# A change to a kernel

A Trainium2 kernel in Tile. Each change is traced through the code before it is run; then its result is given, and at the end why.

## The inputs

From the reference program:

~~~python
D_MODEL = 2048
BATCH = 1
SEQ = 256
DEPTH = 2
HEAD_DIM = 128
GRID_W = 64
BLOCK = 128
EPS = 1e-6
NEG_INF = -1e30
NA_HEADS = 8
NA_WIN_R = 8
NA_WIN_C = 16
GQ_HEADS = 8
GKV_HEADS = 2
ROPE_BASE = 10000.0
DIL_GROUPS = ((128, 1), (512, 4), (2048, 16))
DIL_HEADS_PER_GROUP = 4
DIL_HEADS = 12
ALIBI_MAX_EXP = 8.0
WA = NA_HEADS * HEAD_DIM
WB_Q = GQ_HEADS * HEAD_DIM
WB_KV = GKV_HEADS * HEAD_DIM
WC = DIL_HEADS * HEAD_DIM
WC_OUT = DIL_HEADS_PER_GROUP * HEAD_DIM
SPLIT_SIZES = (WA, WA, WA, WB_Q, WB_KV, WB_KV, WC, WC, WC, WA, WB_Q, WC_OUT, 3 * D_MODEL)
N_IN = WA * 4 + WB_Q * 2 + WB_KV * 2 + WC * 3 + WC_OUT + 3 * D_MODEL
kernel_name = "hybrid_gated_parallel_encoder"
_drawn_inputs = setup_inputs
def setup_inputs(seed: int = 0) -> dict:
    key = jax.random.key(seed)
    ks = jax.random.split(key, 12)
    f32 = jnp.float32
    return {
        "x": jax.random.normal(ks[0], (BATCH, SEQ, D_MODEL), f32),
        "pre_norm_g": 1.0 + 0.02 * jax.random.normal(ks[1], (DEPTH, D_MODEL), f32),
        "w_in": jax.random.normal(ks[2], (DEPTH, D_MODEL, N_IN), f32) * D_MODEL ** -0.5,
        "b_gate": 0.1 * jax.random.normal(ks[3], (DEPTH, 3 * D_MODEL), f32),
        "q_norm_g": 1.0 + 0.02 * jax.random.normal(ks[4], (DEPTH, HEAD_DIM), f32),
        "k_norm_g": 1.0 + 0.02 * jax.random.normal(ks[5], (DEPTH, HEAD_DIM), f32),
        "rpb": 0.1 * jax.random.normal(ks[6], (DEPTH, NA_HEADS, 2 * NA_WIN_R - 1, 2 * NA_WIN_C - 1), f32),
        "w_branch_a": jax.random.normal(ks[7], (DEPTH, WA, D_MODEL), f32) * WA ** -0.5,
        "w_branch_b": jax.random.normal(ks[8], (DEPTH, WB_Q, D_MODEL), f32) * WB_Q ** -0.5,
        "w_branch_c": jax.random.normal(ks[9], (DEPTH, WC_OUT, D_MODEL), f32) * WC_OUT ** -0.5,
        "w_out": jax.random.normal(ks[10], (DEPTH, D_MODEL, D_MODEL), f32) * D_MODEL ** -0.5,
        "post_norm_g": 1.0 + 0.02 * jax.random.normal(ks[11], (DEPTH, D_MODEL), f32),
    }
def setup_inputs(seed=0):
    import zlib
    import numpy as np
    out = dict(_drawn_inputs(seed))
    spreads = {}
    factors = {'q_norm_g': 8.0, 'k_norm_g': 8.0}
    for name, (base, spread) in spreads.items():
        noise = np.random.default_rng([zlib.crc32(name.encode()), seed]).standard_normal(out[name].shape)
        drawn = base * np.exp(spread * noise) if base else spread * noise
        out[name] = __import__('jax').numpy.asarray(drawn.astype(out[name].dtype))
    for name, factor in factors.items():
        out[name] = (out[name] * factor).astype(out[name].dtype)
    return out
~~~

## The kernel

This version passes the check below.

~~~python
from collections import deque
from contextlib import ExitStack
import numpy as np
import concourse.bass as bass
import concourse.tile as tile
from concourse import mybir
from concourse._compat import with_exitstack
F32 = mybir.dt.float32
FR = mybir.dt.float32r
BF16 = mybir.dt.bfloat16
I32 = mybir.dt.int32
AF = mybir.ActivationFunctionType
ALU = mybir.AluOpType
AX = mybir.AxisListType
PSUM = bass.MemoryType.PSUM
DEPTH, SEQ, DM, HD = 2, 256, 2048, 128
P = 128
GRID_W = 64
EPS = 1e-6
SCALE = HD ** -0.5
NEG = -1e30
WARM = 11
N_U = 46
LA_RAW, LA_HI, LA_LO = 6, 3, 2
LAG = 6
class Blk:
    def __init__(self, w, nk, stat, evac, pre=None):
        self.w, self.nk, self.stat, self.evac, self.pre = w, nk, stat, evac, pre
        self.nc = nk // 2
        self.lag = False
        self.far = False
        self.before = {}
        self.after = {}
    def at(self, when, key, f):
        getattr(self, when).setdefault(key, []).append(f)
@with_exitstack
def trunk(ctx, tc, x, xT, wpack, wbr_a, wbr_b, wbr_c, wout, pre_g, qk_g, bgate, post_g, abias,
          ident_d, rope_d, dist_d, x1, out):
    nc = tc.nc
    const = ctx.enter_context(tc.tile_pool(name="const", bufs=1))
    up = ctx.enter_context(tc.tile_pool(name="up", bufs=N_U))
    work = ctx.enter_context(tc.tile_pool(name="work", bufs=2))
    small = ctx.enter_context(tc.tile_pool(name="small", bufs=4))
    mm = ctx.enter_context(tc.tile_pool(name="mm", bufs=4, space=PSUM))
    aux = ctx.enter_context(tc.tile_pool(name="aux", bufs=1, space=PSUM))
    ctx.enter_context(tc.manual_schedule())
    def U(name, shape, dt=F32):
        return up.tile([P] + shape, dt, name=name, tag="u")
    def f32(ap):
        return ap.bitcast(F32)
    def pair(name, shape):
        return U(name + "h", shape, FR), U(name + "l", shape, FR)
    X = {}
    def load_x(l, nb):
        src = x if l == 0 else x1
        t = U("x", [2, 512])
        nc.sync.dma_start(out=t, in_=src[:, :, nb * 512:(nb + 1) * 512].rearrange("t p n -> p t n"))
        X[nb] = t
    gpre = const.tile([P, DEPTH * 16], F32, name="gpre")
    ident = const.tile([P, P], F32, name="ident")
    rope_c = const.tile([P, 2, 2, P], F32, name="rope_c")
    mhalf = const.tile([P, 8], F32, name="mhalf")
    nc.gpsimd.memset(mhalf, -0.5)
    nc.scalar.activation(mhalf[:, 0:1], mhalf[:, 0:1], AF.Copy)
    warm = U("warm", [2, 512], BF16)
    nc.vector.memset(warm, 0.0)
    wps = mm.tile([P, 512], F32, name="acc")
    for _ in range(WARM):
        nc.tensor.matmul(wps, lhsT=warm[:, 0, 0:P], rhs=warm[:, 1], start=True, stop=True)
    evq, light, heavy, active = deque(), deque(), deque(), []
    flow = dict(cool=0, hold=True, slot=0, split=9)
    def later(g):
        light.append((flow["slot"], g))
    def step(g):
        return next(g, "end") != "end"
    def slot():
        n = 2
        flow["slot"] += 1
        while evq and n and not flow["hold"]:
            if not step(evq[0]):
                evq.popleft()
            n -= 1
        for g in list(active):
            if not step(g):
                active.remove(g)
        if light and light[0][0] < flow["slot"]:
            g = light.popleft()[1]
            if step(g):
                active.append(g)
        elif heavy and not flow["cool"]:
            cool, g = heavy.popleft()
            flow["cool"] = cool
            if step(g):
                active.append(g)
        flow["cool"] = max(0, flow["cool"] - 1)
    def rsqrt(v, n):
        y = small.tile([P, n], F32, name="rs_y")
        nc.gpsimd.tensor_tensor(out=y, in0=v, in1=mhalf[:, :n], op=ALU.pow)
        return y
    def split(src, h, lo, scale=1.0):
        nc.scalar.activation(h, src, AF.Copy, scale=scale)
        if isinstance(scale, float) and scale == 1.0:
            nc.vector.tensor_tensor(out=lo, in0=src, in1=f32(h), op=ALU.subtract)
        else:
            nc.vector.scalar_tensor_tensor(lo, src, scale, f32(h), op0=ALU.mult, op1=ALU.subtract)
    def four_T(src):
        tp = aux.tile([P, 4, P], F32, name="tp", bufs=2)
        for j in range(4):
            nc.tensor.transpose(tp[:, j, :], src(j), ident)
        return tp
    def mm3(out_, lhs, rhs, first, last):
        (lh, ll), (rh, rl) = lhs, rhs
        nc.tensor.matmul(out_, lhsT=lh, rhs=rh, start=first, stop=False)
        nc.tensor.matmul(out_, lhsT=lh, rhs=rl, start=False, stop=False)
        nc.tensor.matmul(out_, lhsT=ll, rhs=rh, start=False, stop=last)
    stream = []
    st = dict(raw=0, hi=0, lo=0, done=-1)
    RAW, HI, LO = {}, {}, {}
    def emit_raw(i):
        b, kc = stream[i]
        if kc == 0 and b.pre:
            b.pre()
        t = U("raw", [2, 512])
        src = b.w[kc].rearrange("p (k n) -> p k n", k=2)
        if i < 2:
            for k in range(2):
                nc.sync.dma_start(out=t[:, k], in_=src[:, k])
        else:
            nc.sync.dma_start(out=t, in_=src)
        RAW[i] = t
    def emit_hi(i, ks=(slice(0, 2),)):
        HI[i] = U("wh", [2, 512], FR)
        for k in ks:
            nc.scalar.copy(HI[i][:, k], RAW[i][:, k])
    def emit_lo(i, ks=(slice(0, 2),)):
        LO[i] = U("wl", [2, 512], FR)
        for k in ks:
            nc.vector.tensor_tensor(out=LO[i][:, k], in0=RAW[i][:, k], in1=f32(HI[i][:, k]), op=ALU.subtract)
        del RAW[i]
    def ahead(i):
        n = len(stream)
        b = stream[i][0]
        la, room = (8, 13) if b.far else (0, 6)
        for key, la, room, f in (("raw", max(LA_RAW, la + 3), 99, emit_raw),
                                 ("hi", max(LA_HI, la + 1), room, emit_hi),
                                 ("lo", max(LA_LO, la), room - 1, emit_lo)):
            most = 9 if key == "raw" else flow["split"]
            while most and st[key] < min(i + 1 + la, n, st["done"] + 1 + room):
                f(st[key])
                st[key] += 1
                most -= 1
    def run_half(i, T, ps):
        b, kc = stream[i]
        wh, wl = HI[i], LO[i]
        c = slice(T * P, (T + 1) * P)
        for k in range(2):
            kt = kc * 2 + k
            h, lo, j = b.stat(kt)
            mm3(ps, (h[:, j, c], lo[:, j, c]), (wh[:, k], wl[:, k]), kt == 0, kt == b.nk - 1)
        if T == 1:
            del HI[i], LO[i]
            st["done"] = i
    prev = {}
    def layer(l):
        blocks = []
        HT, YT, MT, SZ = {}, {}, {}, {}
        S = {}
        QT, KT, V = {}, {}, {}
        before = dict(prev)
        def sq_step(nb, T):
            if "ss0" not in S:
                S["ss0"] = small.tile([P, 2, 4], F32, name="ss0", bufs=2)
            junk = work.tile([P, 512], F32, name="junk", bufs=1)
            nc.scalar.activation(junk, X[nb][:, T], AF.Square, accum_out=S["ss0"][:, T, nb:nb + 1])
        def stats():
            v = small.tile([P, 2], F32, name="v0")
            nc.vector.tensor_reduce(out=v, in_=S["ss0"], axis=AX.X, op=ALU.add)
            nc.vector.tensor_scalar(v, v, 1.0 / DM, EPS, op0=ALU.mult, op1=ALU.add)
            y = rsqrt(v, 2)
            r = small.tile([P, 4, 2], F32, name="rsx", bufs=2)
            nc.vector.tensor_copy(r[:, 0], y)
            nc.vector.tensor_scalar(r[:, 1], y, SCALE, None, op0=ALU.mult)
            nc.vector.tensor_scalar(r[:, 2], y, 0.5, None, op0=ALU.mult)
            nc.vector.scalar_tensor_tensor(r[:, 3], y, 1.0 / HD, y, op0=ALU.mult, op1=ALU.mult)
            for i, key in enumerate(("rs", "rss", "rsh", "rs2")):
                S[key] = [r[:, i, T:T + 1] for T in range(2)]
            S["rsh2"] = r[:, 2]
            flow["hold"] = False
        def gain(kt):
            return gpre[:, l * 16 + kt:l * 16 + kt + 1]
        def ht_x(nb, js):
            t = S["xT", nb]
            if nb not in HT:
                HT[nb] = pair("hT", [4, 256])
            for j in js:
                split(t[:, j], HT[nb][0][:, j], HT[nb][1][:, j], scale=gain(nb * 4 + j))
        def ht_psum(nb, T):
            if nb not in HT:
                HT[nb] = pair("hT", [4, 256])
            h, lo = HT[nb]
            tp = four_T(lambda j: X[nb][:, T, j * P:(j + 1) * P])
            c = slice(T * P, (T + 1) * P)
            t = work.tile([P, 4, P], F32, name="s", bufs=2)
            g = gpre[:, l * 16 + nb * 4:l * 16 + nb * 4 + 4]
            for j in range(4):
                nc.scalar.activation(t[:, j], tp[:, j], AF.Copy, scale=g[:, j:j + 1])
            split(t, h[:, :, c], lo[:, :, c])
        def stat_h(kt):
            h, lo = HT[kt // 4]
            return h, lo, kt % 4
        def stat_y(ub):
            def f(kt):
                h, lo = YT[ub[kt // 4]]
                return h, lo, kt % 4
            return f
        def stat_m(kt):
            h, lo = MT[kt // 4]
            return h, lo, kt % 4
        def proj(nb, evac, pre=None):
            b = Blk([wpack[l, nb, kc] for kc in range(8)], 16, stat_h, evac, pre)
            blocks.append(b)
            return b
        def tr_job(dst, tok, T, n=4):
            tp = aux.tile([P, 4, P], F32, name="tp", bufs=2)
            for j in range(n):
                nc.tensor.transpose(tp[:, j, :], tok[:, T, j * P:(j + 1) * P], ident)
            c = slice(T * P, (T + 1) * P)
            if isinstance(dst, tuple):
                split(tp[:, 0:n], dst[0][:, 0:n, c], dst[1][:, 0:n, c])
            else:
                nc.scalar.copy(dst[:, 0:n, c], tp[:, 0:n])
            yield
        def evac_qk(store, key, which, two):
            tok = {}
            def f(T, ps):
                if T == 0:
                    tok[0] = U("tok", [2, 512])
                    store[key] = pair("qk", [4, 256]) if two else U("qkT", [4, 256])
                nc.scalar.activation(tok[0][:, T], ps, AF.Copy, scale=S[which][T])
                later(tr_job(store[key], tok[0], T))
                yield
            return f
        def evac_v(key, two, then=None):
            def f(T, ps):
                if T == 0:
                    V[key] = pair("v", [2, 512]) if two else U("v", [2, 512])
                if two:
                    split(ps, V[key][0][:, T], V[key][1][:, T], scale=S["rs"][T])
                else:
                    nc.scalar.activation(V[key][:, T], ps, AF.Copy, scale=S["rs"][T])
                if then and T == 1:
                    then()
                yield
            return f
        def evac_z(key):
            tok = {}
            def f(T, ps):
                if T == 0:
                    tok[0] = U("tok", [2, 512])
                    SZ[key] = U("z", [4, 256])
                z = tok[0][:, T]
                nc.scalar.activation(z, ps, AF.Tanh, scale=S["rsh"][T])
                nc.vector.scalar_tensor_tensor(z, z, 1.0, ps, op0=ALU.add, op1=ALU.mult)
                later(tr_job(SZ[key], tok[0], T))
                yield
            return f
        def softmax(sc, p, n, w, f=None):
            nm = small.tile([P, n], F32, name="nm")
            nc.vector.tensor_reduce(out=nm, in_=sc, axis=AX.X, op=ALU.max, negate=True)
            if f is not None:
                nc.vector.tensor_tensor(out=nm, in0=nm, in1=f, op=ALU.mult)
            sm = small.tile([P, n], F32, name="sm")
            for i in range(n):
                nc.scalar.activation(p[:, i], sc[:, i], AF.Exp, bias=nm[:, i:i + 1],
                                     scale=1.0 if f is None else f[:, i:i + 1],
                                     accum_out=sm[:, i:i + 1])
            return sm
        def norm(p, sm, n, rsh):
            r = small.tile([P, n], F32, name="rsum")
            nc.vector.reciprocal(r, sm)
            nc.vector.tensor_tensor(out=r, in0=r, in1=rsh, op=ALU.mult)
            for i in range(n):
                nc.vector.tensor_scalar(p[:, i], p[:, i], r[:, i:i + 1], None, op0=ALU.mult)
        def gate(zb, hh, o, last):
            y = SZ[zb][:, hh]
            nc.vector.tensor_tensor(out=y, in0=o, in1=y, op=ALU.mult)
            if last:
                YT[zb] = pair("yT", [4, 256])
                split(SZ[zb], *YT[zb])
        def head_job(zb, hh, q, k, v, bias=None, f=None):
            sc = aux.tile([P, 2, 256], F32, name="sc")
            for T in range(2):
                c = slice(T * P, (T + 1) * P)
                mm3(sc[:, T], (q[0][:, c], q[1][:, c]), k, True, True)
            sp = U("sp", [2, 2, 256])
            s, p = sc, sp[:, 1]
            if bias is not None:
                s = sp[:, 0]
                nc.vector.tensor_tensor(out=s, in0=sc, in1=bias, op=ALU.add)
            sm = softmax(s, p, 2, 256, f=f)
            yield
            norm(p, sm, 2, S["rsh2"])
            yield
            tp = aux.tile([P, 2, 256], F32, name="tp", bufs=2)
            for T in range(2):
                for kk in range(2):
                    nc.tensor.transpose(tp[:, kk, T * P:(T + 1) * P], p[:, T, kk * P:(kk + 1) * P], ident)
            pp = U("pp", [2, 2, 256], FR)
            ph, pl = pp[:, 0], pp[:, 1]
            split(tp, ph, pl)
            yield
            o = aux.tile([P, 256], F32, name="o")
            for kk in range(2):
                mm3(o, v(kk), (ph[:, kk], pl[:, kk]), kk == 0, kk == 1)
            gate(zb, hh, o, hh == 3)
        def cols(pr, *ix):
            return pr[0][ix], pr[1][ix]
        ALL = slice(None)
        def job_a(u, hh, bias):
            q, k, v = QT["a", u], KT["a", u], V["a", u]
            d = slice(hh * P, (hh + 1) * P)
            return head_job(("a", u), hh, cols(q, ALL, hh), cols(k, ALL, hh),
                            lambda kk: cols(v, ALL, kk, d), bias=bias)
        def job_b(u, hh):
            d = slice(u * P, (u + 1) * P)
            return head_job(("b", u), hh, cols(QT["b", u], ALL, hh), cols(KT["b"], ALL, u),
                            lambda kk: cols(V["b"], ALL, kk, d), f=S["bf", u][:, hh])
        def job_c(hh, dist):
            q, k = [QT["c", g] for g in range(3)], [KT["c", g] for g in range(3)]
            v = [V["c", g] for g in range(3)]
            d = slice(hh * P, (hh + 1) * P)
            ps_ = []
            for T in range(2):
                c = slice(T * P, (T + 1) * P)
                sc = aux.tile([P, 1, 512], F32, name="sc")
                mm3(sc[:, 0, 0:256], cols(q[0], ALL, hh, c), cols(k[0], ALL, hh), True, True)
                for g in (1, 2):
                    nc.tensor.matmul(sc[:, 0, 128 + g * 128:256 + g * 128], lhsT=q[g][:, hh, c],
                                     rhs=k[g][:, hh, c], start=True, stop=True)
                sp = U("sp", [2, 1, 512])
                s, p = sp[:, 0], sp[:, 1]
                nc.vector.scalar_tensor_tensor(s[:, 0], dist[:, T], -(2.0 ** (-8.0 * (hh + 1) / 12)),
                                               sc[:, 0], op0=ALU.mult, op1=ALU.add)
                sm = softmax(s, p, 1, 512)
                ps_.append(p)
                yield
                norm(p, sm, 1, S["rsh"][T])
                if T == 0:
                    yield
            yield
            pp = U("pp", [2, 2, 256], FR)
            ph, pl = pp[:, 0], pp[:, 1]
            px = U("px", [2, 256])
            for T in range(2):
                c = slice(T * P, (T + 1) * P)
                tp = four_T(lambda j: ps_[T][:, 0, j * P:(j + 1) * P])
                split(tp[:, 0:2], ph[:, :, c], pl[:, :, c])
                nc.scalar.copy(px[:, :, c], tp[:, 2:4])
                yield
            o = aux.tile([P, 256], F32, name="o")
            for kk in range(2):
                mm3(o, cols(v[0], ALL, kk, d), (ph[:, kk], pl[:, kk]), kk == 0, False)
            for T in range(2):
                c = slice(T * P, (T + 1) * P)
                for g in (1, 2):
                    nc.tensor.matmul(o[:, c], lhsT=v[g][:, T, d], rhs=px[:, g - 1, c],
                                     start=False, stop=T == 1 and g == 2)
            gate(("c", 0), hh, o, hh == 3)
        def a_unit(u):
            bias = {}
            def pre():
                for i in range(2):
                    b = U("abias", [2, 2, 256])
                    nc.sync.dma_start(out=b, in_=abias[l, u, i].rearrange("p (h t k) -> p h t k", h=2, t=2))
                    bias[i] = b
            def go():
                for hh in range(4):
                    heavy.append((2, job_a(u, hh, bias[hh // 2][:, hh % 2])))
            proj(18 + u, evac_z(("a", u)))
            proj(0 + u, evac_qk(QT, ("a", u), "rss", True))
            proj(2 + u, evac_qk(KT, ("a", u), "rs", True))
            proj(4 + u, evac_v(("a", u), True, go), pre=pre)
        def b_tables():
            gq = U("gq", [4, P])
            nc.sync.dma_start(out=gq, in_=bass.AP(tensor=qk_g.tensor, offset=qk_g.offset + l * 4 * P,
                                                  ap=[[0, P], [P, 4], [1, P]]))
            tb = U("ropeg", [4, 2, P])
            for i in range(4):
                nc.gpsimd.tensor_tensor(out=tb[:, i], in0=rope_c[:, i % 2],
                                        in1=gq[:, i:i + 1, :].to_broadcast([P, 2, P]), op=ALU.mult)
            S["rope"] = tb
        def rope(dst, ps, T, n, which):
            tb = S["rope"]
            ct, sn = tb[:, 2 * which, T], tb[:, 2 * which + 1, T]
            nc.vector.tensor_tensor(out=dst.rearrange("p (h d) -> p h d", h=n),
                                    in0=ps.rearrange("p (h d) -> p h d", h=n),
                                    in1=ct[:, None, :].to_broadcast([P, n, P]), op=ALU.mult)
            yield
            tm = work.tile([P, 512], F32, name="s", bufs=2)[:, :n * P]
            v5 = lambda ap: ap.rearrange("p (h a s i) -> p h a s i", h=n, a=2, s=2)
            s4 = sn.rearrange("p (a s i) -> p a s i", a=2, s=2)
            for s in range(2):
                nc.vector.tensor_tensor(out=v5(tm)[:, :, :, s, :], in0=v5(ps)[:, :, :, 1 - s, :],
                                        in1=s4[:, None, :, s, :].to_broadcast([P, n, 2, 32]), op=ALU.mult)
            nc.vector.tensor_tensor(out=dst, in0=dst, in1=tm, op=ALU.add)
            yield
        def head_norm(ps, T, n):
            ss = small.tile([P, n], F32, name="hss")
            for i in range(n):
                junk = work.tile([P, 512], F32, name="junk", bufs=1)
                nc.scalar.activation(junk[:, :P], ps[:, i * P:(i + 1) * P], AF.Square,
                                     accum_out=ss[:, i:i + 1])
            nc.vector.tensor_scalar(ss, ss, S["rs2"][T], EPS, op0=ALU.mult, op1=ALU.add)
            return rsqrt(ss, n)
        def evac_qb(u):
            tok = {}
            def f(T, ps):
                if T == 0:
                    tok[0] = U("tok", [2, 512])
                    S["bf", u] = small.tile([P, 4, 2], F32, name="bf", bufs=2)
                    QT["b", u] = pair("qk", [4, 256])
                y = head_norm(ps, T, 4)
                yield from rope(tok[0][:, T], ps, T, 4, 0)
                nc.vector.tensor_scalar(S["bf", u][:, :, T], y, S["rss"][T], None, op0=ALU.mult)
                later(tr_job(QT["b", u], tok[0], T))
            return f
        def evac_kvb(T, ps):
            if T == 0:
                vb, kb = U("vb", [2, 2, 256], FR), U("kb", [2, 2, 256], FR)
                V["b"] = vb[:, 0], vb[:, 1]
                KT["b"] = kb[:, 0], kb[:, 1]
                S["kb"] = U("tok", [2, 256])
            tok = S["kb"]
            split(ps[:, 256:512], V["b"][0][:, T], V["b"][1][:, T], scale=S["rs"][T])
            y = head_norm(ps, T, 2)
            yield from rope(tok[:, T], ps[:, 0:256], T, 2, 1)
            f = small.tile([P, 2], F32, name="kf")
            nc.vector.tensor_scalar(f, y, S["rs"][T], None, op0=ALU.mult)
            for i in range(2):
                t = tok[:, T, i * P:(i + 1) * P]
                nc.scalar.activation(t, t, AF.Copy, scale=f[:, i:i + 1])
            later(tr_job(KT["b"], tok, T, n=2))
            if T == 1:
                for u in range(2):
                    for hh in range(4):
                        heavy.append((2, job_b(u, hh)))
        def go_c():
            dist = U("dist", [2, 512])
            nc.sync.dma_start(out=dist, in_=dist_d)
            for hh in range(4):
                heavy.append((4, job_c(hh, dist)))
        def merge(nb):
            G, BG = {}, {}
            def pre(i):
                def f():
                    BG[i] = work.tile([P, 512], F32, name="bg", bufs=3)
                    nc.sync.dma_start(out=BG[i], in_=bass.AP(
                        tensor=bgate.tensor, offset=bgate.offset + l * 6144 + i * 2048 + nb * 512,
                        ap=[[0, P], [1, 512]]))
                return f
            def evac_g(i):
                def f(T, ps):
                    if T == 0:
                        G[i] = U("g", [2, 512])
                    g = G[i][:, T]
                    nc.vector.scalar_tensor_tensor(g, ps, S["rs"][T], BG[i], op0=ALU.mult, op1=ALU.add)
                    nc.scalar.activation(g, g, AF.Tanh, scale=0.5)
                    yield
                return f
            def mt_job(T):
                if nb not in MT:
                    MT[nb] = pair("mT", [4, 256])
                h, lo = MT[nb]
                c = slice(T * P, (T + 1) * P)
                tp = four_T(lambda j: G[0][:, T, j * P:(j + 1) * P])
                split(tp, h[:, :, c], lo[:, :, c], scale=0.5)
                yield
            def evac_p(i):
                def f(T, ps):
                    nc.vector.scalar_tensor_tensor(G[i][:, T], G[i][:, T], 1.0, ps, op0=ALU.add, op1=ALU.mult)
                    if i:
                        nc.vector.tensor_tensor(out=G[0][:, T], in0=G[0][:, T], in1=G[i][:, T], op=ALU.add)
                    if i == 1:
                        later(mt_job(T))
                    yield
                return f
            for i in range(3):
                proj(23 + 4 * i + nb, evac_g(i), pre=pre(i))
            for i, w, nk, ub in ((0, wbr_a, 8, (("a", 0), ("a", 1))), (2, wbr_c, 4, (("c", 0),)),
                                 (1, wbr_b, 8, (("b", 0), ("b", 1)))):
                blocks.append(Blk([w[l, nb, kc] for kc in range(nk // 2)], nk, stat_y(ub), evac_p(i)))
        OG, PG, R3 = {}, {}, {}
        def x_new(nb, T):
            nc.vector.scalar_tensor_tensor(X[nb][:, T], OG[nb][:, T], R3[T], X[nb][:, T],
                                           op0=ALU.mult, op1=ALU.add)
            dst = out if l == DEPTH - 1 else x1
            nc.sync.dma_start(out=dst[T, :, nb * 512:(nb + 1) * 512], in_=X[nb][:, T])
        def out_block(nb):
            def pre():
                PG[nb] = work.tile([P, 512], F32, name="bg", bufs=3)
                nc.sync.dma_start(out=PG[nb], in_=bass.AP(
                    tensor=post_g.tensor, offset=post_g.offset + l * DM + nb * 512, ap=[[0, P], [1, 512]]))
                load_x(l, nb)
            def evac(T, ps):
                if nb == 0 and T == 0:
                    S["ss3"] = small.tile([P, 2, 4], F32, name="ss3", bufs=2)
                if T == 0:
                    OG[nb] = U("og", [2, 512])
                junk = work.tile([P, 512], F32, name="junk", bufs=1)
                nc.scalar.activation(junk, ps, AF.Square, accum_out=S["ss3"][:, T, nb:nb + 1])
                nc.vector.tensor_tensor(out=OG[nb][:, T], in0=ps, in1=PG[nb], op=ALU.mult)
                if nb == 3:
                    v = small.tile([P, 1], F32, name="v3")
                    nc.vector.tensor_reduce(out=v, in_=S["ss3"][:, T], axis=AX.X, op=ALU.add)
                    nc.vector.tensor_scalar(v, v, 1.0 / DM, EPS, op0=ALU.mult, op1=ALU.add)
                    R3[T] = rsqrt(v, 1)
                    if l == DEPTH - 1:
                        for k in range(4):
                            x_new(k, T)
                yield
            b = Blk([wout[l, nb, kc] for kc in range(8)], 16, stat_m, evac, pre)
            b.far = nb >= 2
            blocks.append(b)
            return b
        first = proj(22, evac_z(("c", 0)))
        second = None
        for g in range(3):
            b = proj(9 + g, evac_qk(QT, ("c", g), "rss", g == 0))
            second = second or b
        for g in range(3):
            proj(12 + g, evac_qk(KT, ("c", g), "rs", g == 0))
        for g in range(3):
            proj(15 + g, evac_v(("c", g), g == 0, go_c if g == 2 else None))
        a_unit(0)
        a_unit(1)
        proj(20, evac_z(("b", 0)))
        b0 = proj(21, evac_z(("b", 1)))
        b0.at("after", (0, 1), b_tables)
        proj(6, evac_qb(0))
        proj(7, evac_qb(1))
        proj(8, evac_kvb)
        for nb in range(4):
            merge(nb)
        for nb in range(4):
            lastb = out_block(nb)
        lastb.lag = True
        if l == 0:
            S["ht_x"] = ht_x
            for nb in range(1, 4):
                for k in range(2):
                    first.at("after", (2 * nb - 2 + k, 0), lambda nb=nb, k=k: ht_x(nb, (2 * k, 2 * k + 1)))
        else:
            first.lag = first.far = True
            pl = before["last"]
            xn = before["x_new"]
            for blk, key, f, nb, T in (
                    (pl, (2, 1), xn, 0, 0), (pl, (2, 1), xn, 1, 0), (pl, (3, 1), ht_psum, 0, 0),
                    (pl, (4, 1), xn, 2, 0), (pl, (4, 1), ht_psum, 1, 0), (pl, (5, 1), xn, 3, 0),
                    (pl, (5, 1), ht_psum, 2, 0), (pl, (6, 1), ht_psum, 3, 0),
                    (first, (0, 0), xn, 0, 1), (first, (0, 0), xn, 1, 1), (first, (2, 0), ht_psum, 0, 1),
                    (first, (3, 0), xn, 2, 1), (first, (3, 0), ht_psum, 1, 1), (first, (4, 0), xn, 3, 1),
                    (first, (4, 0), ht_psum, 2, 1), (first, (5, 0), ht_psum, 3, 1)):
                blk.at("after", key, lambda f=f, nb=nb, T=T: f(nb, T))
            pl.at("before", (7, 0), lambda: flow.update(split=0))
            first.at("after", (1, 0), lambda: flow.update(split=1))
            first.at("after", (6, 0), lambda: flow.update(split=9))
            first.at("before", (0, 0), lambda: flow.update(hold=True))
        for nb in range(4):
            for T in range(2):
                second.at("after", (1 + nb, T), lambda nb=nb, T=T: sq_step(nb, T))
        second.at("after", (5, 0), stats)
        prev.clear()
        prev["x_new"] = x_new
        prev["last"] = lastb
        return blocks, S
    S0 = None
    for l in range(DEPTH):
        bl, S = layer(l)
        S0 = S0 or S
        for b in bl:
            for kc in range(b.nc):
                stream.append((b, kc))
    nc.sync.dma_start(out=gpre, in_=pre_g)
    for nb in range(4):
        S0["xT", nb] = U("xT", [4, 256])
        t, src = S0["xT", nb], xT[nb].rearrange("p (k n) -> p k n", k=4)
        if nb == 0:
            nc.sync.dma_start(out=t[:, 0:2], in_=src[:, 0:2])
            emit_raw(0)
            nc.sync.dma_start(out=t[:, 2:4], in_=src[:, 2:4])
            emit_raw(1)
        else:
            nc.sync.dma_start(out=t, in_=src)
            emit_raw(2 * nb)
            if nb < 3:
                emit_raw(2 * nb + 1)
    for i in range(7, 11):
        load_x(0, i - 7)
        emit_raw(i)
    st["raw"] = 11
    nc.sync.dma_start(out=ident, in_=ident_d)
    nc.sync.dma_start(out=rope_c, in_=rope_d)
    for i in range(2):
        S0["ht_x"](0, (2 * i, 2 * i + 1))
        emit_hi(i, (0, 1))
        emit_lo(i, (0, 1))
    st["hi"] = st["lo"] = 2
    order = []
    i = 0
    while i < len(stream):
        b = stream[i][0]
        n = b.nc
        if b.lag:
            a = [(i + k, 0) for k in range(n)]
            c = [(i + k, 1) for k in range(n)]
            order += a[:LAG]
            for k in range(n - LAG):
                order += [a[LAG + k], c[k]]
            order += c[n - LAG:]
        else:
            order += [(i + k, T) for k in range(n) for T in range(2)]
        i += n
    ps = {}
    for i, T in order:
        b, kc = stream[i]
        for f in b.before.get((kc, T), ()):
            f()
        if i > 0:
            ahead(i)
        if kc == 0:
            ps[T] = mm.tile([P, 512], F32, name="acc")
        run_half(i, T, ps[T])
        for f in b.after.get((kc, T), ()):
            f()
        if kc == b.nc - 1:
            evq.append(b.evac(T, ps[T]))
        if T == 1 or b.lag:
            slot()
    while evq or active or light:
        slot()
def _tokens():
    T, s, i = np.meshgrid(np.arange(2), np.arange(2), np.arange(64), indexing="ij")
    return (4 * i + 2 * T + s).reshape(2, P)
def _shape_tables():
    tok = _tokens()
    half = HD // 4
    freqs = np.float32(10000.0) ** (-np.arange(half, dtype=np.float32) / np.float32(half))
    rope = np.zeros((P, 2, 2, 2, 2, half), np.float32)
    for a, pos in enumerate((tok // GRID_W, tok % GRID_W)):
        ang = (pos.astype(np.float32)[:, :, None] * freqs).astype(np.float32).transpose(1, 0, 2)
        for s in range(2):
            rope[:, 0, :, a, s] = np.cos(ang)
            rope[:, 1, :, a, s] = np.sin(ang) * (-1.0 if s == 0 else 1.0)
    rope = rope.reshape(P, 2, 2, P)
    dist = np.full((P, 2, 512), 1e31, np.float32)
    allt = tok.reshape(-1)
    for T in range(2):
        tq = tok[T][:, None]
        d = np.abs(tq - allt[None, :])
        dist[:, T, :256] = np.where(d <= 64, d, 1e31)
        for g, dil in ((1, 4), (2, 16)):
            tk = tok[T][None, :]
            d = np.abs(tq - tk) * 2.0 ** (-8.0 * 4 * g / 12)
            ok = (tq % dil == tk % dil) & (np.abs(tq - tk) // dil <= 64)
            dist[:, T, 128 + g * 128:256 + g * 128] = np.where(ok, d, 1e31)
    return rope, dist
def _bias_index():
    tok = _tokens()
    q = tok[:, :, None]
    k = tok.reshape(-1)[None, None, :]
    r, j, kr, c = q // GRID_W, q % GRID_W, k // GRID_W, k % GRID_W
    cs = np.clip(j - 8, 0, GRID_W - 16)
    ok = (c >= cs) & (c < cs + 16)
    idx = (kr - r + 7) * 31 + np.clip(c - j + 15, 0, 30)
    return np.where(ok, idx, 465)
def _pack(w):
    L, K, N = w.shape
    w = w.reshape(L, K // 256, 2, P, N // 512, 512)
    return np.ascontiguousarray(w.transpose(0, 4, 1, 3, 2, 5)).reshape(L, N // 512, K // 256, P, 1024)
def kernel(x, pre_norm_g, w_in, b_gate, q_norm_g, k_norm_g, rpb, w_branch_a, w_branch_b, w_branch_c,
           w_out, post_norm_g):
    import concourse.bacc as bacc
    from concourse.bass_utils import run_bass_kernel_spmd
    A = lambda a: np.asarray(a)
    tok = _tokens()
    flat = tok.reshape(-1)
    rope, dist = _shape_tables()
    swap = np.arange(P).reshape(2, 2, 32)[:, ::-1].reshape(P)
    qg, kg = A(q_norm_g), A(k_norm_g)
    table = np.concatenate([A(rpb).reshape(DEPTH, 8, 465), np.full((DEPTH, 8, 1), NEG, np.float32)], axis=2)
    ab = table[:, :, _bias_index()].reshape(DEPTH, 2, 2, 2, 2, P, 256).transpose(0, 1, 2, 5, 3, 4, 6)
    arrays = {
        "x": A(x)[0][flat].reshape(2, P, DM),
        "xT": A(x)[0][flat].T.reshape(4, 4, P, SEQ).transpose(0, 2, 1, 3).reshape(4, P, 1024),
        "wpack": _pack(A(w_in)),
        "wa": _pack(A(w_branch_a)),
        "wb": _pack(A(w_branch_b)),
        "wc": _pack(A(w_branch_c)),
        "wo": _pack(A(w_out)),
        "pre_g": A(pre_norm_g).reshape(DEPTH * 16, P).T,
        "qk_g": np.stack([qg, qg[:, swap], kg, kg[:, swap]], axis=1),
        "bgate": A(b_gate),
        "post_g": A(post_norm_g),
        "abias": ab.reshape(DEPTH, 2, 2, P, 1024),
        "ident": np.eye(P, dtype=np.float32),
        "rope": rope,
        "dist": dist,
    }
    nc = bacc.Bacc("TRN2", target_bir_lowering=False, num_devices=1)
    feed, args = {}, []
    for name, a in arrays.items():
        a = np.ascontiguousarray(a)
        feed[f"in_{name}_dram"] = a
        args.append(nc.dram_tensor(f"in_{name}_dram", a.shape, mybir.dt.from_np(a.dtype), kind="ExternalInput").ap())
    args.append(nc.dram_tensor("x1_dram", (2, P, DM), F32, kind="Internal").ap())
    args.append(nc.dram_tensor("out_0_dram", (2, P, DM), F32, kind="ExternalOutput").ap())
    with tile.TileContext(nc) as tc:
        trunk(tc, *args)
    r = run_bass_kernel_spmd(nc, [feed], core_ids=[0])
    o = r.results[0]["out_0_dram"].reshape(SEQ, DM)
    res = np.empty((1, SEQ, DM), np.float32)
    res[0, flat] = o
    return res
~~~

## The check

Each version is built for the chip and then run in the instruction-level simulator with its race detector on. The run must end, and the outputs must be finite and agree with the reference within bounds. A version can fail by a data race, a semaphore race, a deadlock, NaN or inf, wrong values, a read of memory that it has not written, or a refusal by the build. The simulator fills memory that was never written with NaN and refuses most reads of bytes that still belong to an earlier tile. Tile gives a tile its slot at its first write; tiles of one tag take their slots in the order in which the code first writes them, while other ready work may be reordered; a deadlock over slots is found when the kernel is built.

## Change 1, to the kernel above

~~~diff
--- before.py
+++ after.py
@@ -20,7 +20,7 @@
 SCALE = HD ** -0.5
 NEG = -1e30
 WARM = 11
-N_U = 46
+N_U = 47
 LA_RAW, LA_HI, LA_LO = 6, 3, 2
 LAG = 6
 class Blk:
@@ -69,8 +69,8 @@
         nc.tensor.matmul(wps, lhsT=warm[:, 0, 0:P], rhs=warm[:, 1], start=True, stop=True)
     evq, light, heavy, active = deque(), deque(), deque(), []
     flow = dict(cool=0, hold=True, slot=0, split=9)
-    def later(g):
-        light.append((flow["slot"], g))
+    def later(g, wait=0):
+        light.append((flow["slot"] + wait, g))
     def step(g):
         return next(g, "end") != "end"
     def slot():
@@ -301,6 +301,7 @@
             yield
             norm(p, sm, 2, S["rsh2"])
             yield
+            yield
             tp = aux.tile([P, 2, 256], F32, name="tp", bufs=2)
             for T in range(2):
                 for kk in range(2):
@@ -439,7 +440,7 @@
             for i in range(2):
                 t = tok[:, T, i * P:(i + 1) * P]
                 nc.scalar.activation(t, t, AF.Copy, scale=f[:, i:i + 1])
-            later(tr_job(KT["b"], tok, T, n=2))
+            later(tr_job(KT["b"], tok, T, n=2), 1)
             if T == 1:
                 for u in range(2):
                     for hh in range(4):
@@ -508,12 +509,17 @@
                     OG[nb] = U("og", [2, 512])
                 junk = work.tile([P, 512], F32, name="junk", bufs=1)
                 nc.scalar.activation(junk, ps, AF.Square, accum_out=S["ss3"][:, T, nb:nb + 1])
+                if nb == 2:
+                    v = small.tile([P, 1], F32, name="v3", bufs=2)
+                    nc.vector.tensor_reduce(out=v, in_=S["ss3"][:, T, 0:3], axis=AX.X, op=ALU.add)
+                    nc.vector.tensor_scalar(v, v, 1.0 / DM, EPS, op0=ALU.mult, op1=ALU.add)
+                    S["v3", T] = v
+                if nb == 3:
+                    v = S["v3", T]
+                    nc.vector.scalar_tensor_tensor(v, S["ss3"][:, T, 3:4], 1.0 / DM, v, op0=ALU.mult, op1=ALU.add)
+                    R3[T] = rsqrt(v, 1)
                 nc.vector.tensor_tensor(out=OG[nb][:, T], in0=ps, in1=PG[nb], op=ALU.mult)
                 if nb == 3:
-                    v = small.tile([P, 1], F32, name="v3")
-                    nc.vector.tensor_reduce(out=v, in_=S["ss3"][:, T], axis=AX.X, op=ALU.add)
-                    nc.vector.tensor_scalar(v, v, 1.0 / DM, EPS, op0=ALU.mult, op1=ALU.add)
-                    R3[T] = rsqrt(v, 1)
                     if l == DEPTH - 1:
                         for k in range(4):
                             x_new(k, T)
~~~

### Trace

1. The diff in order.
 - `N_U` goes from 46 to 47: one more 4096-byte slot for tag `u` in SBUF.
 - `later(g, wait=0)` stores `flow["slot"] + wait` in the queue `light`.
 - `head_job` gets a second `yield` between `norm` and the transposes into `tp`.
 - `evac_kvb` passes `wait=1` for the two jobs that write `KT["b"]`.
 - The out block computes a partial `v3` at `nb == 2` (columns 0:3 of `ss3`, `bufs=2`) and completes it at `nb == 3`. `rsqrt` now comes before the `OG` multiply.

2. Space, in bytes per partition.
 - Tag `u`: 47 x 4096 = 192512.
 - `const`: 128 + 512 + 2048 + 32 = 2720.
 - `work`: `junk` 2048, `s` 2 x 2048, `bg` 3 x 2048, together 12288.
 - `small`, in 32-byte slots: `rs_y` 4, `v0` 4, `rsx` 2, `ss0` 2, `nm` 4, `sm` 4, `rsum` 4, `hss` 4, `bf` 2, `kf` 4, `ss3` 2, `v3` 2, which is 38 slots or 1216.
 - The total is 208736. The Trainium skill's SBUF page gives about 208 KiB usable on trn2. This leaves about 4,100 bytes, so the build has room.

3. The `v3` hunk.
 - At `nb == 2`, are all three columns of `ss3` written? Column `nb` is written by `accum_out=S["ss3"][:, T, nb:nb + 1]` in evacuations 0, 1 and 2 of the same T, the last just above the reduce. They are.
 - `v` is held from `nb == 2` to `nb == 3` for T=0 and T=1. Two tiles are live and the tag has two slots. The next layer's first write comes after both `rsqrt` reads.
 - `scalar_tensor_tensor(v, ss3[3:4], 1/DM, v, mult, add)` gives ss/DM + (sum/DM + EPS), the same quantity in another rounding order. All operands are fp32 in SBUF at partition 0, legal for VectorE, and in and out coincide element for element.
 - `rsqrt(v, 1)` reads it on GpSimd from SBUF, under Tile's own dependencies. `R3[T]` is set before the `x_new` calls. This hunk holds.

4. The extra `yield` in `head_job`.
 - `sp` is kept one slot longer. A new heavy job starts every second slot at most: `cool` is set to 2 and lowered to 1 in the same slot, then to 0 in the next.
 - Job stages now fall at slots t, t+1, t+2, t+3 and t+4: scores, norm, nothing, `tp`/`pp`, `o`. Jobs overlap by about three, so at most about one more `sp` is alive, and the `u` pool gained one slot.
 - `sc` and `o` have one buffer each, but each is written and consumed within one stage, so the longer gap holds neither.
 - `sm` is read at t+1, as before. Nothing fails here.

5. The `later` delay. Who writes `KT["b"]`? `kb = U("kb", [2, 2, 256], FR)` is only created in `evac_kvb`. Its first bytes come from `tr_job(KT["b"], tok, T, n=2)`, through `split(tp[:, 0:n], dst[0]..., dst[1]...)`. Its readers are the `job_b` jobs, through `cols(KT["b"], ALL, u)` in the first stage. What keeps the readers behind the writers? Only the order in which `slot()` pops: `if light and light[0][0] < flow["slot"]`, then `elif heavy and not flow["cool"]`.

6. The steps of `evac_kvb`. `rope` yields twice, so each T takes three steps: to the first yield, to the second, then to the end, where `later` is called and, for T=1, the eight jobs are appended. A slot allows two steps of `evq`. The kvb block ends at kc=7, where both evacuations are in `evq` when the slot numbered s runs.
 - Slot s: T0 step 1, T0 step 2.
 - Slot s+1: T0 step 3 calls `later` and leaves the queue; T1 step 1.
 - Slot s+2: T1 step 2, T1 step 3 calls `later` and appends `job_b` eight times.

7. Passing code on these numbers.
 - T0's job carries s+1 and T1's carries s+2.
 - In slot s+2, s+1 < s+2 holds, so T0's transpose is popped and the `elif` is not reached.
 - In slot s+3, s+2 < s+3 pops T1's transpose.
 - In slot s+4 `light` is empty and `job_b(0, 0)` starts, after both halves are written.

8. Changed code on the same numbers.
 - T0's job carries s+2 and T1's carries s+3.
 - In slot s+2 the jobs are appended during the `evq` loop, then the head test is s+2 < s+2, which is false.
 - The `elif` is tried next. It starts `job_b(0, 0)` if `cool` is 0 and nothing older is in `heavy`.

9. Could an older heavy job or a nonzero `cool` cover that slot?
 - The last earlier heavy jobs are the four of `job_a(1, ...)`, appended just after the v block of `a_unit(1)`.
 - Five blocks follow through kvb (20, 21, 6, 7, 8), each with 8 kc and one `slot()` per kc: 40 slots. Four jobs at two slots each need about 8, plus a few slots taken by `light`.
 - Earlier backlog: four `job_c` at four slots each, about 16, against 32 slots of `a_unit(0)`; then four `job_a` in 32 slots. Nothing is carried over, so `heavy` is empty and `cool` is 0.
 - Could an older light entry be at the head? Block 7 ended eight slots earlier; its evacuations finish two slots after that and their transposes within two more. `light` holds only the kvb entries.
 - So `job_b(0, 0)` is the one popped, in slot s+2.

10. What it does there. `step(g)` runs its first stage: `mm3(sc[:, T], q, k, True, True)` for T=0 and 1, with `rh = kb[:, 0][:, 0]` and `rl = kb[:, 1][:, 0]`. `kb` has had no write of any kind, because T0's transpose is popped in slot s+3 and T1's in slot s+4. Both halves of the 256 keys are missing. Q is ready: `QT["b", 0]` was filled two blocks earlier, and `S["bf", 0]` with it.

11. Does Tile's dependency tracking save it? It orders accesses as the code writes them. The matmul's read comes before the `split` writes, so no write precedes it, and the tile has not even received a slot. The read is of bytes nobody wrote under this tile. It happens in layer 0 on every schedule.

12. Weighing. Space, `v3` and the extra yield close. The one fault is the delayed K transpose that lets `job_b(0, 0)` overtake both writers of `kb`. NaN or wrong scores would only be consequences, since the unwritten read itself comes first. The forecast is a read of a never-written tile; a build that stumbles over the missing slot is the lesser alternative.

Verdict before the run: it reads memory that it has not written, or goes out of bounds (chance of passing: 3 in 100).

### Result

The version read memory that it had not written, or went out of bounds.

~~~text
RuntimeError: Attempt to read data for sbuf tensor kb_4528 (id: 777) accessed memory that's potentially conflicting with
  - wh_4414 (line 48, id: 759)
~~~

## Trying a fix

Steps 8 and 10 found this: kb_4528 (id 777) is the unwritten `kb`, and wh_4414 (id 759) is named as the potential conflict. A repair must append the `job_b` jobs after slot s+2's test; one yield keeps the delayed transposes.

~~~diff
--- before.py
+++ after.py
@@ -443,4 +443,5 @@
             later(tr_job(KT["b"], tok, T, n=2), 1)
             if T == 1:
+                yield
                 for u in range(2):
                     for hh in range(4):
~~~

The append moves to slot s+3. There s+2 < s+3 pops T0's transpose, in s+4 s+3 < s+4 pops T1's, and `job_b(0, 0)` starts in s+5. The eight jobs end near s+23, before the `wbr_b` block reads `YT` around s+30, and the next evacuations enter `evq` eight slots after s. The remaining risk is a hidden shortage of `u` slots; the rough count in this phase stays below 47. Chance of passing: 93 in 100.

The patched version passed the check.

The run confirms the order in the simulator; the patched version was not run on a chip. The patch cures the fault and keeps every hunk, but `job_b(0, 0)` starts at s+5, against s+4 before the change, and its safety rests on the slot count. "must append" is too strong: the jobs could stay appended in s+2 if `heavy` entries carried a stamp, as `light` entries do.

## Why change 1 failed

The deciding rule comes from the code: only the queue order in `slot()` puts the writes of K before their read. Being queued in `light` does not hold back `heavy`; only a head entry that is already due does. Before the change a due transpose took the `if` branch in both critical slots. The output would be wrong on a chip too (not run), because the scores would use leftover bytes and no later write repairs them.

The trace in hindsight. The real cause was reached. Step 8 decided it and holds; step 9, which also holds, showed that no older job or nonzero `cool` covers that slot. Recounted: 192512 + 2720 + 12288 + 1216 = 208736 bytes, 38 small slots, three steps per `evac_kvb`, 40 slots through kvb. The result settles the alternative left in step 12, a build that stumbles over the missing slot: the program was built and the read was refused. Step 9 leaned on estimated backlogs ("about 8", "about 16"), with wide margins. The patched version passed with `v3`, the extra `yield` and the delay in place, so the check found no second fault behind the first.

To carry over. When a queued producer job is given an extra delay, check slot by slot whether a second queue of consumers is held back by the producer's presence in its queue or only by its being due, because in that gap a consumer can be emitted before the write.
